# A change to a kernel

A Trainium2 kernel in raw Bass. Each change is traced through the code before it is run; then its result is given, and at the end why.

## The inputs

From the reference program:

~~~python
D_MODEL = 1024
BATCH = 1
SEQ = 256
DEPTH = 2
HEAD_DIM = 64
MOBA_HEADS = 8
MOBA_BLOCK = 256
MOBA_TOPK = 3
MOBA_Q_CHUNK = 32
SSM_D_INNER = D_MODEL
SSM_HEADDIM = 64
SSM_HEADS = SSM_D_INNER // SSM_HEADDIM
SSM_GROUPS = 4
SSM_STATE = 128
SSM_CONV = 4
SSM_CHUNK = 128
DT_MIN = 0.001
DT_MAX = 0.1
A_INIT_MAX = 16.0
DIL_HEADS = D_MODEL // HEAD_DIM
DIL_BRANCHES = ((128, 1), (512, 4), (2048, 16))
DIL_BLOCK = 128
REL_BUCKETS = 32
REL_MAX_DIST = 2048
REL_HEADS = max(MOBA_HEADS, DIL_HEADS)
FFN_DENSE = 2816
N_EXPERTS = 8
MOE_TOPK = 2
FFN_EXPERT = 3584
DEEPNORM_ALPHA = (2.0 * DEPTH) ** 0.25
DEEPNORM_BETA = (8.0 * DEPTH) ** -0.25
LN_EPS = 1e-5
RMS_EPS = 1e-5
N_EVEN = (DEPTH + 1) // 2
N_ODD = DEPTH // 2
MOBA_W = MOBA_HEADS * HEAD_DIM
SSM_BC = SSM_GROUPS * SSM_STATE
SSM_XBC = SSM_D_INNER + 2 * SSM_BC
EVEN_SPLITS = (MOBA_W, 2 * MOBA_W, 3 * MOBA_W, 3 * MOBA_W + SSM_D_INNER, 3 * MOBA_W + SSM_D_INNER + SSM_XBC)
EVEN_MIX = MOBA_W + SSM_D_INNER
~~~

The reference program's inputs, by name, type and shape:

~~~text
x: float32 [1, 256, 1024]
rel_bias: float32 [32, 16]
ln_mix_g: float32 [2, 1024]
ln_mix_b: float32 [2, 1024]
ln_ffn_g: float32 [2, 1024]
ln_ffn_b: float32 [2, 1024]
even_w_in: float32 [1, 1024, 4624]
even_conv_w: float32 [1, 4, 2048]
even_conv_b: float32 [1, 2048]
even_dt_bias: float32 [1, 16]
even_A_log: float32 [1, 16]
even_D: float32 [1, 16]
even_norm_g: float32 [1, 1024]
even_w_out: float32 [1, 1536, 1024]
ffn_w_in: float32 [1, 1024, 5632]
ffn_w_down: float32 [1, 2816, 1024]
odd_w_qkv: float32 [1, 1024, 3072]
odd_w_out: float32 [1, 1024, 1024]
moe_router: float32 [1, 1024, 8]
moe_w_in: float32 [1, 8, 1024, 7168]
moe_w_down: float32 [1, 8, 3584, 1024]
~~~

## The kernel

This version passes the check below. Parts that the changes do not touch are left out, as marked.

~~~python
import math
from contextlib import ExitStack, contextmanager
import numpy as np
import concourse.bass as bass
from concourse import mybir
F32 = mybir.dt.float32
F32R = mybir.dt.float32r
BF16 = mybir.dt.bfloat16
ALU = mybir.AluOpType
ACT = mybir.ActivationFunctionType
AX_X = mybir.AxisListType.X
P = 128
SEQ = 256
D = 1024
TT = SEQ // P
KC = D // P
HD = 64
EH = 8
OH = 16
SH = 16
# ... lines 21 to 24 left out
NE = 8
FE = 3584
BUCKETS = 32
# ... lines 28 to 31 left out
RAW = 6
# ... lines 33 to 38 left out
C_W = 784
def shape_constants():
# ... lines 41 to 50 left out
    hot = np.zeros((BUCKETS + 1, 2, 512), np.float32)
# ... lines 52 to 60 left out
        hot[BUCKETS, 1, col] = math.log(seen) / QSCALE if seen else MASKED
    return c, hot
class Tally:
# ... lines 64 to 66 left out
    def at(self, back=0):
        v = self.n - back
        for i, k in self.loops:
            v = i * k + v
        return v
# ... lines 72 to 77 left out
def rounds(eng, count, steps):
    first = {t: t.n for t in steps}
# ... lines 80 to 91 left out
def trunk(nc, x, rel_bias, ln_mix_g, ln_mix_b, ln_ffn_g, ln_ffn_b, even_w_in, even_conv_w,
# ... lines 93 to 95 left out
    with ExitStack() as ctx:
        def sb(name, shape, dt=F32):
            return ctx.enter_context(nc.sbuf_tensor(name, shape, dt))
        def sem(name):
            return ctx.enter_context(nc.semaphore(name))
# ... lines 101 to 103 left out
        t_hi = sb("t_hi", [P, 12 * SEQ], F32R)
        t_lo = sb("t_lo", [P, 12 * SEQ], F32R)
        aT_hi = sb("aT_hi", [P, 512], F32R)
        aT_lo = sb("aT_lo", [P, 512], F32R)
        xn = sb("xn", [P, TT, D])
        con = sb("con", [P, C_W])
        zt = sb("zt", [P, 512], BF16)
        arena = sb("arena", [P, 17200])
        rel33 = sb("rel33", [BUCKETS + 1, OH])
        pcol = sb("pcol", [P, 80])
        w_dt = sb("w_dt", [P, KC, SH])
        hpar = sb("hpar", [P, 3, SH])
        dts = sb("dts", [P, 8, TT * SH])
        acs = sb("acs", [P, TT, SH])
# ... lines 118 to 125 left out
        rout = sb("rout", [P, KC, NE])
# ... lines 127 to 134 left out
        ident = con[:, C_ID:C_ID + P]
        upper = con[:, C_UP:C_UP + P]
        upper_ones = con[:, C_UP:C_UP + 2 * P]
        ones = con[:, C_ONE:C_ONE + P]
# ... lines 139 to 149 left out
        hot = arena[0:BUCKETS + 1, 12336:12336 + 1024].rearrange("p (l s) -> p l s", l=2)
        crow = arena[0:80, 16432:16560]
        tbs = arena[0:OH, 13360:14384].rearrange("p (l s) -> p l s", l=2)
# ... lines 153 to 161 left out
        F_o = area(0, OH * SEQ).rearrange("p (h s) -> p h s", h=OH)
        qz_o = area(4096, OH * SEQ).rearrange("p (h s) -> p h s", h=OH)
# ... lines 164 to 166 left out
        mix_o = area(4096, TT * D).rearrange("p (t c) -> p t c", t=TT)
        a_sb = area(14336, 512)
        s_sb = area(14848, 512)
        acc = area(0, TT * D).rearrange("p (t c) -> p t c", t=TT)
        Pm = area(2048, TT * P).rearrange("p (t j) -> p t j", t=TT)
# ... lines 172 to 177 stand in the diff
        mT_lo = t_lo[:, :].rearrange("p (c s) -> p c s", c=12)
        xg_hi = t_hi[:, 0:D].rearrange("p (c j) -> p c j", c=KC)
        xg_lo = t_lo[:, 0:D].rearrange("p (c j) -> p c j", c=KC)
        ps = ctx.enter_context(nc.psum_tensor("ps", [P, 8, 512], F32))
        table = nc.dram_tensor("bias_by_distance", [2, OH, 512], F32, kind="Internal").ap()
        raw_in = [sem(f"raw_in{i}") for i in range(RAW)]
        hi_done = sem("hi_done")
# ... lines 185 to 190 stand in the diff
        tab_sb = sem("tab_sb")
        tab_out = sem("tab_out")
        F_in = sem("F_in")
        tr_ps = sem("tr_ps")
        tr_hi = sem("tr_hi")
        tr_lo = sem("tr_lo")
        proj_ps = sem("proj_ps")
# ... lines 198 to 203 stand in the diff
        acs_ps = sem("acs_ps")
        acs_sb = sem("acs_sb")
        s_ps = sem("s_ps")
        neg_max = sem("neg_max")
        p_sb = sem("p_sb")
# ... lines 209 to 248 left out
        sc_add = sem("sc_add")
        zeroed = sem("zeroed")
        done = sem("done")
# ... lines 252 to 266 left out
        def _(sp):
            unit = Tally()
            def load(src, chunks):
                slot = unit.n % RAW
                if unit.started(RAW - 1) and (unit.loops or unit.n >= RAW):
                    sp.wait_ge(lo_done, unit.at(RAW - 1))
# ... lines 273 to 278 stand in the diff
                    load(w_in[:, 4 * half:4 * half + 4, c0:c0 + 512], 4)
            w_o = even_w_out[0].rearrange("(k p) n -> p k n", p=P)
            for u in range(6):
                load(w_o[:, 2 * u:2 * u + 2, :], 2)
            f_in = ffn_w_in[0].rearrange("(k p) n -> p k n", p=P)
            f_dn = ffn_w_down[0].rearrange("(k p) n -> p k n", p=P)
            def ffn_in(c):
                load(f_in[:, :, bass.ds(c, 256)], KC)
                load(f_in[:, :, bass.ds(c + FFN, 256)], KC)
            ffn_in(0)
            with rounds(sp, (FFN_STEPS - 1) // 2, {unit: 6}) as i:
# ... lines 290 to 310 left out
            def all_experts():
                with rounds(sp, NE, {unit: 42}) as e:
                    up_block(e, 0)
                    up_block(e, FE)
                    with rounds(sp, FE_STEPS - 1, {unit: 6}) as f:
# ... lines 316 to 320 left out
            sp.wait_ge(rt_dve, 4)
            with sp.If(sp.value_load(runs[0:1, 0:1], min_val=NE, max_val=NE * ROUNDS) > NE):
                all_experts()
            sp.wait_ge(x_new, 4 * TT)
            sp.dma_start(out[0].rearrange("(t p) c -> p t c", p=P), xn[:, :, :]).then_inc(done, 16)
            sp.wait_ge(done, 16)
        @block.gpsimd
# ... lines 328 to 337 stand in the diff
            pool.dma_start(crow[64:80, :], even_conv_b[0].rearrange("(c p) -> c p", p=P)).then_inc(con_in, 16)
            pool.dma_start(w_dt[:, :, :], even_w_in[0].rearrange("(k p) n -> p k n", p=P)[:, :, 4608:4624]).then_inc(con_in, 16)
            for n, src in enumerate((even_dt_bias, even_A_log, even_D)):
# ... lines 341 to 347 stand in the diff
            pool.dma_start(F_e, bass.AP(table.tensor, table.offset, [[1, P], [512, EH], [1, SEQ]])).then_inc(F_in, 16)
            pool.wait_ge(att_sb, 2)
            pool.dma_start(normg, everywhere(even_norm_g[0], D)).then_inc(par_in, 16)
            pool.wait_ge(mix_sb, 1)
            pool.dma_start(F_o, bass.AP(table.tensor, table.offset + OH * 512, [[1, P], [512, OH], [1, SEQ]])).then_inc(F_in, 16)
            pool.memset(qz_o, 0.0).then_inc(set_up, 1)
# ... lines 354 to 356 left out
            pool.dma_start(rout[:, :, :], moe_router[0].rearrange("(k p) e -> p k e", p=P)).then_inc(con_in, 16)
# ... lines 358 to 362 left out
        def _(act):
            unit = Tally()
            def hi():
                n = unit.n
                turn = 16 * (n // RAW + 1)
                for i, k in unit.loops:
                    turn = i * (16 * k // RAW) + turn
                act.wait_ge(raw_in[n % RAW], turn)
                if unit.loops or n >= CUT:
                    act.wait_ge(w_used, unit.at(CUT - 1))
# ... lines 373 to 379 left out
            def project_evac(n):
# ... lines 381 to 383 left out
                for b in range(2):
                    src = ps[:, 2 * (n % 2) + b, :]
                    if kind == "z":
                        act.activation(zs[:, b, c0 - 1536:c0 - 1024], src, ACT.Silu).then_inc(proj_sb, 1)
                    elif kind == "v":
                        at = c0 - (1024 if even else 2048)
                        act.activation((v_e if even else v_o)[:, b, at:at + 512], src, ACT.Copy).then_inc(proj_sb, 1)
                    elif kind == "k":
                        at = (c0 - (512 if even else 1024)) // P + 2 * b
                        act.activation((kT_e if even else kT_o)[:, at:at + 2, :], src.rearrange("p (c s) -> p c s", c=2), ACT.Copy).then_inc(proj_sb, 1)
                    elif kind == "x":
                        at = (c0 - 2560) // P + 2 * b
                        act.activation(xp[:, at:at + 2, CONV - 1:], src.rearrange("p (c s) -> p c s", c=2), ACT.Copy).then_inc(proj_sb, 1)
                    else:
                        if b == 0:
                            act.wait_ge(set_up, 4 if even else 5)
                        h0 = 2 * (c0 // P + 2 * b)
                        q = qz_e if even else qz_o
                        for s in range(2):
                            rows = slice(HD * s, HD * s + HD)
                            act.activation(q[rows, h0 + s:h0 + s + 3:2, :], src[rows, :].rearrange("p (c s) -> p c s", c=2), ACT.Copy).then_inc(proj_sb, 1)
# ... lines 405 to 408 left out
            def attention(heads, work, first):
                p = work[:, 0:1024].rearrange("p (b s) -> p b s", b=2)
                for g, (t, hs) in enumerate(groups(heads)):
                    act.wait_ge(neg_max, first + g + 1)
                    if g >= 2:
                        act.wait_ge(pT_ps, first + g - 1)
                    w = 512 // len(hs)
                    for m, h in enumerate(hs):
                        act.activation(p[:, g % 2, m * w:(m + 1) * w], ps[:, g % 2, m * w:(m + 1) * w], ACT.Exp,
# ... lines 418 to 423 left out
            for n, (kind, _) in enumerate(EVEN):
                hi()
                hi()
                if n >= 1:
# ... lines 428 to 443 stand in the diff
            for b in range(4):
                act.wait_ge(xs_ps, b + 1)
                act.activation(xs[:, b // 2, 512 * (b % 2):512 * (b % 2) + 512], ps[:, b, :], ACT.Copy).then_inc(xs_sb, 1)
            for h in range(SH):
# ... lines 448 to 450 left out
                act.activation(decay[:, h % 2, :], tmpd[:, h % 2, :], ACT.Exp).then_inc(dec_sb, 1)
            act.wait_ge(dt_dve, 5)
            act.activation(gss[:, 1, :], gss[:, 0, :], ACT.Sqrt).then_inc(dt_act, 1)
# ... lines 454 to 460 left out
            def ffn_silu():
                act.wait_ge(h_ps, h_c.up())
                if a_c.started():
                    act.wait_ge(a_dve, a_c.at())
                a_c.up()
                act.activation(s_sb, ps[:, 4, :], ACT.Silu).then_inc(s_act, 1)
            def ffn_hi(first=False):
                act.wait_ge(a_dve, a_c.at())
                if not first:
                    act.wait_ge(w_used, unit.at(1))
                act.activation(aT_hi[:, :], a_sb, ACT.Copy).then_inc(aT_h, 1)
            def turned():
                act.wait_ge(aT_ps, t_c.up())
                act.activation(aT_hi[:, :], ps[:, 2, :], ACT.Copy).then_inc(aT_h, 1)
# ... lines 475 to 504 left out
            act.activation(l1[:, 5, :], l1[:, 4, :], ACT.Exp).then_inc(rt_act, 1)
# ... lines 506 to 514 left out
            def silu():
                act.wait_ge(h_ps, h_c.up())
                act.wait_ge(a_dve, a_c.at())
# ... lines 518 to 545 left out
        def _(dve):
# ... lines 547 to 549 left out
            def mine(ins):
                ins.then_inc(own_sem[0], 1)
                own.up()
            def settle():
                dve.wait_ge(own_sem[0], own.at())
# ... lines 555 to 566 left out
            def conv(j):
# ... lines 568 to 570 left out
                for k in range(1, CONV):
                    settle()
                    for c in range(4 * j, 4 * j + 4):
                        ins = dve.scalar_tensor_tensor(out=cv[:, c, :], in0=xp[:, c, k:k + SEQ], scalar=pcol[:, 16 * k + c:16 * k + c + 1],
                                                       in1=cv[:, c, :], op0=ALU.mult, op1=ALU.add)
                        if k == CONV - 1 and c == 4 * j + 3:
                            ins.then_inc(conv_raw, 1)
                        else:
                            mine(ins)
            def attention(heads, work, first, banks):
                pT = work[:, 1024:2048].rearrange("p (b s) -> p b s", b=2)
                gs = groups(heads)
                def maxima(g):
                    t, hs = gs[g]
                    dve.wait_ge(s_ps, first + g + 1)
# ... lines 586 to 589 left out
                    dve.tensor_scalar(rneg[:, g % 2, 0:len(hs)], rmx[:, g % 2, 0:len(hs)], -QSCALE, None, ALU.mult).then_inc(neg_max, 1)
                def turned(g):
                    dve.wait_ge(pT_ps, first + g + 1)
                    if g >= 2:
                        dve.wait_ge(pv_ps, first + g - 1)
# ... lines 595 to 608 left out
                dve.wait_ge(pv_ps, first + len(gs))
                mix = mix_e if heads == EH else mix_o
                for t in range(TT):
                    for half in range(heads // 8):
                        dve.tensor_tensor(mix[:, t, 512 * half:512 * half + 512].rearrange("p (h c) -> p h c", h=8),
                                          ps[:, banks + t * (heads // 8) + half, :].rearrange("p (h c) -> p h c", h=8),
                                          rinv[:, t, 8 * half:8 * half + 8].rearrange("p (h o) -> p h o", o=1).to_broadcast([P, 8, HD]),
                                          ALU.mult).then_inc(att_sb, 1)
            def layer_norm(n, parts):
# ... lines 618 to 620 left out
                for t in range(TT):
                    for half in range(2):
                        cols = slice(512 * half, 512 * half + 512)
                        mine(dve.scalar_tensor_tensor(out=xn[:, t, cols], in0=xn[:, t, cols], scalar=ALPHA, in1=parts(t, half),
                                                      op0=ALU.mult, op1=ALU.add))
                settle()
                for t in range(TT):
                    for half in range(2):
                        mine(dve.bn_stats(stat[:, t, half, :], xn[:, t, 512 * half:512 * half + 512]))
# ... lines 630 to 633 left out
                dve.tensor_scalar(rstd[:, :, 0], mv[:, :, 1], EPS, None, ALU.add).then_inc(ln_var, 1)
                dve.wait_ge(ln_sd, n + 1)
                mine(dve.reciprocal(rstd[:, :, 2], rstd[:, :, 1]))
                settle()
                for t in range(TT):
                    mine(dve.tensor_scalar(xn[:, t, :], xn[:, t, :], mv[:, t, 0:1], rstd[:, t, 2:3], ALU.subtract, ALU.mult))
                settle()
                dve.wait_ge(par_in, 16 * (3 + 2 * n))
                for t in range(TT):
                    mine(dve.tensor_tensor(xn[:, t, :], xn[:, t, :], gb[:, 0, :], ALU.mult))
                settle()
# ... lines 645 to 702 stand in the diff
            for t in range(TT):
                dve.wait_ge(xs_sb, 2 * t + 2)
                dve.tensor_tensor(xdt[:, t, :].rearrange("p (h c) -> p h c", h=SH), xs[:, t, :].rearrange("p (h c) -> p h c", h=SH),
                                  per_head(dts[:, 0, SH * t:SH * t + SH]), ALU.mult).then_inc(xdt_sb, 1)
            dve.wait_ge(xdt_sb, 2)
            for t in range(TT):
                mine(dve.tensor_tensor(xs[:, t, :].rearrange("p (h c) -> p h c", h=SH), xs[:, t, :].rearrange("p (h c) -> p h c", h=SH),
                                       per_head(hpar[:, 2, :]), ALU.mult))
            def differences(h):
# ... lines 712 to 715 left out
                dve.tensor_scalar(tmpd[:, h % 2, 0:256], ps[:, b, 0:256], acs[:, 0, h:h + 1], 0.0, ALU.subtract, ALU.min).then_inc(seg_sb, 1)
                dve.tensor_scalar(tmpd[:, h % 2, 256:384], ps[:, b, 128:256], acs[:, 1, h:h + 1], 0.0, ALU.subtract, ALU.min).then_inc(seg_sb, 1)
            def masked_cb(g):
# ... lines 719 to 722 left out
                dve.tensor_tensor(cbm[:, g % 2, 0:128], ps[:, b, 0:128], upper, ALU.mult).then_inc(cb_sb, 1)
                dve.tensor_copy(cbm[:, g % 2, 128:256], ps[:, b, 128:256]).then_inc(cb_sb, 1)
                dve.tensor_tensor(cbm[:, g % 2, 256:384], ps[:, b, 256:384], upper, ALU.mult).then_inc(cb_sb, 1)
            differences(0)
            for h in range(SH):
                if h % 4 == 0:
                    masked_cb(h // 4)
                if h + 1 < SH:
# ... lines 731 to 733 left out
                dve.tensor_tensor(decay[:, h % 2, :], decay[:, h % 2, :], cbm[:, (h // 4) % 2, :], ALU.mult).then_inc(m_sb, 1)
            dve.wait_ge(y_ps, SH)
            settle()
            for t in range(TT):
                for half in range(2):
                    cols = slice(512 + 512 * half, 1024 + 512 * half)
                    mine(dve.tensor_tensor(mix_e[:, t, cols], ps[:, 2 * t + half, :], xs[:, t, 512 * half:512 * half + 512], ALU.add))
            settle()
            for t in range(TT):
                mine(dve.tensor_tensor(mix_e[:, t, 512:1536], mix_e[:, t, 512:1536], zs[:, t, :], ALU.mult))
            settle()
            gw = D // SG
            for t in range(TT):
                mine(dve.tensor_tensor(xs[:, t, :], mix_e[:, t, 512:1536], mix_e[:, t, 512:1536], ALU.mult))
            settle()
            mine(dve.tensor_reduce(gss[:, 2, :], xs.rearrange("p t (g c) -> p (t g) c", g=SG), AX_X, ALU.add))
            settle()
            dve.tensor_scalar(gss[:, 0, :], gss[:, 2, :], 1.0 / gw, EPS, ALU.mult, ALU.add).then_inc(dt_dve, 2)
            dve.wait_ge(dt_act, 4)
            mine(dve.reciprocal(gss[:, 2, :], gss[:, 1, :]))
            settle()
            for t in range(TT):
                y = mix_e[:, t, 512:1536].rearrange("p (g c) -> p g c", g=SG)
                mine(dve.tensor_tensor(y, y, gss[:, 2, SG * t:SG * t + SG].rearrange("p (g o) -> p g o", o=1).to_broadcast([P, SG, gw]), ALU.mult))
            settle()
            dve.wait_ge(par_in, 16)
            mine(dve.tensor_tensor(mix_e[:, 0, 512:1536], mix_e[:, 0, 512:1536], normg, ALU.mult))
            mine(dve.tensor_tensor(mix_e[:, 1, 512:1536], mix_e[:, 1, 512:1536], normg, ALU.mult))
            settle()
            dve.tensor_copy(rtm[:, 0, :], rneg[:, 0, :]).then_inc(mix_sb, 1)
            transposed_lo(1)
            for _ in range(3):
                lo()
            dve.wait_ge(wout_ps, 1)
# ... lines 768 to 773 stand in the diff
                dve.wait_ge(h_ps, h_c.up())
                dve.tensor_tensor(a_sb, s_sb, ps[:, 5, :], ALU.mult).then_inc(a_dve, 1)
            def act_lo(src):
                dve.wait_ge(aT_h, t_c.up())
                dve.tensor_tensor(aT_lo[:, :], src, aT_hi[:, :].bitcast(F32), ALU.subtract).then_inc(aT_l, 1)
# ... lines 779 to 797 left out
            attention(OH, work_o, len(groups(EH)), 4)
# ... lines 799 to 829 left out
            dve.tensor_tensor(l1[:, 4, :], l1[:, 1, :], l1[:, 0, :], ALU.subtract).then_inc(rt_dve, 1)
# ... lines 831 to 854 left out
            dve.tensor_scalar(runs[:, :], l1[0:1, 0, 1:2], float(NE), None, ALU.add).then_inc(rt_dve, 1)
            dve.wait_ge(rt_dve, 4)
            def select():
                for t in range(TT):
                    dve.tensor_scalar(Pm[:, t, :], jrow, rot[:, 0, t:t + 1], None, ALU.is_equal).then_inc(pm_sb, 1)
# ... lines 860 to 866 left out
            ga_c, y_c, sc_c, mt_c, sa_c = Tally(), Tally(), Tally(), Tally(), Tally()
            def gathered():
                for b in range(2):
                    dve.wait_ge(xg_h, ga_c.up())
                    dve.tensor_tensor(xg_lo[:, 4 * b:4 * b + 4, :].rearrange("p c j -> p (c j)"), ps[:, 6 + b, :],
                                      xg_hi[:, 4 * b:4 * b + 4, :].rearrange("p c j -> p (c j)").bitcast(F32), ALU.subtract).then_inc(xg_l, 1)
            def out_parts():
                dve.wait_ge(yh, y_c.up(2))
                for b in range(2):
                    dve.scalar_tensor_tensor(out=y_lo[:, 512 * b:512 * b + 512], in0=ps[:, 4 + b, :], scalar=cj[:, 0:1],
                                             in1=y_hi[:, 512 * b:512 * b + 512].bitcast(F32), op0=ALU.mult, op1=ALU.subtract).then_inc(yl, 1)
            def add_back():
                for t in range(TT):
                    for half in range(2):
                        dve.wait_ge(sc_ps, sc_c.up())
                        a = acc[:, t, 512 * half:512 * half + 512]
                        dve.tensor_tensor(a, a, ps[:, SC_BANKS[2 * t + half], :], ALU.add).then_inc(sc_add, 1)
            def gate():
                dve.wait_ge(s_act, s_c.up())
                dve.wait_ge(h_ps, h_c.up(2))
                dve.tensor_tensor(a_sb, s_sb, ps[:, 1, :], ALU.mult).then_inc(a_dve, 1)
# ... lines 888 to 893 left out
            n_runs = dve.value_load(runs[0:1, 0:1], min_val=NE, max_val=NE * ROUNDS)
            with rounds(dve, n_runs, {unit: 42, s_c: FE_STEPS, h_c: 2 * FE_STEPS, t_c: FE_STEPS, ga_c: 2, y_c: 2, sc_c: 4, mt_c: 1, own: 4}):
                lo()
                lo()
# ... lines 898 to 907 stand in the diff
                dve.tensor_copy(cj[:, :], ps[:, 3, SEQ:SEQ + 1]).then_inc(pmT_sb, 1)
                turn_round()
                select()
                with rounds(dve, FE_STEPS - 1, {unit: 6, s_c: 1, h_c: 2, t_c: 1}):
# ... lines 912 to 922 left out
            add_back()
            dve.wait_ge(sc_add, n_runs * 4 + 4)
            layer_norm(3, lambda t, half: acc[:, t, 512 * half:512 * half + 512])
        @block.tensor
        def _(pe):
            unit = Tally()
            def arrive():
                slot = unit.n % CUT
                unit.up()
                pe.wait_ge(lo_done, unit.at())
                return slot
            def mm(o, a, b, start=False):
                return pe.matmul(o, a, b, start=start, stop=True, skip_group_check=True)
            def mm3(o, a_hi, a_lo, b_hi, b_lo, start=False):
                mm(o, a_hi, b_hi, start)
                mm(o, a_hi, b_lo)
                return mm(o, a_lo, b_hi)
            def turn_parts(n, src):
                for j, b in enumerate(TR_BANKS[n]):
                    if j >= 4:
                        pe.wait_ge(tr_lo, TR_BEFORE[n] + j - 3)
                    for c in range(2):
                        for t in range(TT):
                            col = (2 * j + c) * P
                            ins = pe.transpose(ps[:, b, c * SEQ + t * P:c * SEQ + t * P + P], src[:, t, col:col + P], ident)
                    ins.then_inc(tr_ps, 1)
            def project(n):
# ... lines 950 to 953 left out
                for half in range(2):
                    slot = arrive()
                    w = [a[:, slot, :].rearrange("p (k n) -> p k n", k=4) for a in (w_hi, w_lo)]
                    for j in range(4 if kind in TRANSPOSED else 2):
                        for k in range(4):
                            kc = 4 * half + k
                            if kind in TRANSPOSED:
                                o = ps[:, b0 + j // 2, (j % 2) * SEQ:(j % 2) * SEQ + SEQ]
                                cols = slice(j * P, j * P + P)
                                ins = mm3(o, w[0][:, k, cols], w[1][:, k, cols], xT_hi[:, kc, :], xT_lo[:, kc, :],
                                          start=(kc == 0 and j % 2 == 0))
                            else:
                                toks = slice(j * P, j * P + P)
                                ins = mm3(ps[:, b0 + j, :], xT_hi[:, kc, toks], xT_lo[:, kc, toks], w[0][:, k, :], w[1][:, k, :], start=(kc == 0))
                    ins.then_inc(w_used, 1)
                mm(ps[:, b0, 0:2], zt[:, 0:P], zt[:, 0:2]).then_inc(proj_ps, 1)
            def attention(heads, first, work, banks):
# ... lines 971 to 981 left out
                def logits(g):
# ... lines 983 to 988 left out
                    for m, h in enumerate(hs):
                        ins = mm(o[:, m * w:(m + 1) * w], q[:, h, t * P:t * P + P], k[:, h // 2, 0:w])
                    ins.then_inc(s_ps, 1)
                def turn(g):
                    pe.wait_ge(p_sb, exps[g])
                    if g >= 2:
                        pe.wait_ge(pT_sb, first + g - 1)
                    for j in range(4):
                        ins = pe.transpose(ps[:, 2 + g % 2, j * P:j * P + P], p[:, g % 2, j * P:j * P + P], ident)
                    ins.then_inc(pT_ps, 1)
                def values(g):
                    t, hs = gs[g]
                    pe.wait_ge(pT_sb, first + g + 1)
                    for m, h in enumerate(hs):
                        b = banks + t * (heads // 8) + h // 8
                        for kc in range(t + 1):
                            j = m * (t + 1) + kc
                            ins = mm(ps[:, b, (h % 8) * HD:(h % 8) * HD + HD], pT[:, g % 2, j * P:j * P + P],
                                     v[:, kc, h * HD:h * HD + HD], start=(h % 8 == 0 and kc == 0))
                    ins.then_inc(pv_ps, 1)
                logits(0)
                for g in range(len(gs)):
                    if g + 1 < len(gs):
                        logits(g + 1)
                    turn(g)
# ... lines 1014 to 1016 left out
            def project_out(n, chunks, banks):
                for _ in range(chunks // 2):
                    slot = arrive()
                    w = [a[:, slot, :].rearrange("p (k n) -> p k n", k=2) for a in (w_hi, w_lo)]
                    for k in range(2):
                        kc = project_out.kc
                        project_out.kc += 1
                        for t in range(TT):
                            for half in range(2):
                                cols = slice(512 * half, 512 * half + 512)
                                toks = slice(t * P, t * P + P)
                                ins = mm3(ps[:, banks + 2 * t + half, :], mT_hi[:, kc, toks], mT_lo[:, kc, toks], w[0][:, k, cols], w[1][:, k, cols],
# ... lines 1029 to 1054 stand in the diff
            pe.wait_ge(conv_act, 4)
            pe.wait_ge(pT_sb, len(groups(EH)))
            for b in range(4):
                for c in range(4):
                    ins = pe.transpose(ps[:, b, c * P:c * P + P], cv[:, 4 * (b % 2) + c, (b // 2) * P:(b // 2) * P + P], ident)
                ins.then_inc(xs_ps, 1)
            pe.wait_ge(acs_sb, 1)
            pe.wait_ge(att_sb, 2)
            def sums(h):
# ... lines 1064 to 1066 left out
                mm(ps[:, b, 0:256], dts[:, 1, h:h + 1].to_broadcast([P, P]), upper_ones, start=True)
                mm(ps[:, b, 128:256], dts[:, 1, SH + h:SH + h + 1].to_broadcast([P, P]), upper).then_inc(seg_ps, 1)
            def group_cb(g):
# ... lines 1070 to 1072 left out
                mm(ps[:, 6 + g % 2, 0:256], B[:, 0:P], C, start=True)
                mm(ps[:, 6 + g % 2, 256:384], B[:, P:SEQ], C[:, P:SEQ]).then_inc(cb_ps, 1)
# ... lines 1075 to 1077 left out
            for h in range(SH):
# ... lines 1079 to 1089 left out
                mm(ps[:, 2 + h // 8, col:col + HD], M[:, 2 * P:3 * P], xh[1]).then_inc(y_ps, 1)
# ... lines 1091 to 1103 left out
            def ffn_up():
                if a_c.started():
                    pe.wait_ge(a_dve, a_c.at())
                a_c.up()
                for bank in (4, 5):
                    slot = arrive()
                    w = [a[:, slot, :].rearrange("p (k n) -> p k n", k=KC) for a in (w_hi, w_lo)]
                    for j in range(2):
                        cols = slice(j * P, j * P + P)
                        for kc in range(KC):
                            ins = mm3(ps[:, bank, j * SEQ:j * SEQ + SEQ], w[0][:, kc, cols], w[1][:, kc, cols], xT_hi[:, kc, :], xT_lo[:, kc, :],
                                      start=(j == 0 and kc == 0))
                    ins.then_inc(w_used, 1)
                mm(ps[:, 4, 0:2], zt[:, 0:P], zt[:, 0:2]).then_inc(h_ps, 1)
            def ffn_down():
# ... lines 1119 to 1121 left out
                for k in range(2):
                    for t in range(TT):
                        toks = slice(k * SEQ + t * P, k * SEQ + t * P + P)
                        for half in range(2):
                            cols = slice(512 * half, 512 * half + 512)
                            ins = mm3(ps[:, 2 * t + half, :], aT_hi[:, toks], aT_lo[:, toks], w[0][:, k, cols], w[1][:, k, cols])
                ins.then_inc(w_used, 1)
# ... lines 1129 to 1134 left out
            mm(ps[:, 0, 0:2], zt[:, 0:P], zt[:, 0:2]).then_inc(wout_ps, 1)
            pe.wait_ge(x_new, 2 * TT)
            turn_parts(3, xn)
# ... lines 1138 to 1142 left out
            attention(OH, len(groups(EH)), work_o, 4)
            pe.wait_ge(att_sb, 2 + 4)
            turn_parts(4, mix_o)
            pe.wait_ge(tr_lo, TR_BEFORE[5])
            project_out.kc = 0
            project_out(2, 8, 4)
# ... lines 1149 to 1160 stand in the diff
            mm(ps[:, 5, NE:2 * NE], ones, lg[:, 7, 0:NE])
            mm(ps[:, 5, NE:2 * NE], strict, lg[:, 7, NE:2 * NE])
            mm(ps[:, 5, 2 * NE:3 * NE], ones, lg[:, 7, 0:NE])
            mm(ps[:, 5, 2 * NE:3 * NE], ones, lg[:, 7, NE:2 * NE]).then_inc(rt_ps, 1)
            pm_c, xg_c, y_c, pt_c, sa_c, se_c = Tally(), Tally(), Tally(), Tally(), Tally(), Tally()
            def gather():
                pe.wait_ge(pm_sb, pm_c.up(2))
                for b in range(2):
                    for c in range(4):
                        kc = 4 * b + c
                        for t in range(TT):
                            ins = mm(ps[:, 6 + b, c * P:c * P + P], xn[:, t, kc * P:kc * P + P], Pm[:, t, :], start=(t == 0))
                    ins.then_inc(ga_ps, 1)
            def up(bank):
                for half in range(2):
                    slot = arrive()
                    w = [a[:, slot, :].rearrange("p (k n) -> p k n", k=4) for a in (w_hi, w_lo)]
                    for k in range(4):
                        kc = 4 * half + k
                        ins = mm3(ps[:, bank, :], xg_hi[:, kc, :], xg_lo[:, kc, :], w[0][:, k, :], w[1][:, k, :], start=(kc == 0))
                    ins.then_inc(w_used, 1)
                mm(ps[:, bank, 0:2], zt[:, 0:P], zt[:, 0:2]).then_inc(h_ps, 1)
            def turn():
                pe.wait_ge(a_dve, a_c.at())
                for c in range(4):
                    ins = pe.transpose(ps[:, 2, c * P:c * P + P], a_sb[:, c * P:c * P + P], ident)
                ins.then_inc(aT_ps, 1)
            def down():
                pe.wait_ge(aT_l, t_c.up())
                for u in range(2):
                    slot = arrive()
                    w = [a[:, slot, :].rearrange("p (k n) -> p k n", k=2) for a in (w_hi, w_lo)]
                    for k in range(2):
                        rows = slice((2 * u + k) * P, (2 * u + k) * P + P)
                        for half in range(2):
                            cols = slice(512 * half, 512 * half + 512)
                            ins = mm3(ps[:, 4 + half, :], aT_hi[:, rows], aT_lo[:, rows], w[0][:, k, cols], w[1][:, k, cols])
                    ins.then_inc(w_used, 1)
            def scatter():
                pe.wait_ge(yl, y_c.up(2))
# ... lines 1201 to 1216 stand in the diff
            mm(ps[:, 5, :], zt[:, 0:P], zt[:, :], start=True).then_inc(down_ps, 1)
            gather()
# ... lines 1219 to 1235 stand in the diff
                    turn()
                pe.wait_ge(pmT_sb, pt_c.up(2))
                gather()
# ... lines 1239 to 1245 stand in the diff
_OUTS = [((1, SEQ, D), "float32")]
def kernel(**inputs):
    import numpy as _np
    import concourse.bacc as _bacc
    from concourse import mybir as _mybir
# ... lines 1251 to 1254 left out
    named += list(zip(("const", "hot"), shape_constants()))
# ... lines 1256 to 1263 left out
~~~

## The check

Each version is built for the chip and then run in the instruction-level simulator with its race detector on. The run must end, and the outputs must be finite and agree with the reference within bounds. A version can fail by a data race, a semaphore race, a deadlock, NaN or inf, wrong values, a read of memory that it has not written, or a refusal by the build. The simulator fills memory that was never written with NaN and refuses most reads of bytes that still belong to an earlier tile.

## Change 1, to the kernel above

~~~diff
--- before.py
+++ after.py
@@ -172,6 +172,8 @@
         y_hi = t_hi[:, 1024:2048]
         y_lo = t_lo[:, 1024:2048]
         PmT = t_hi[:, 2048:2048 + SEQ]
+        r_hi = t_hi[:, 2304:2304 + KC * NE]
+        r_lo = t_lo[:, 2304:2304 + KC * NE]
         xT_hi = t_hi[:, 0:KC * SEQ].rearrange("p (c s) -> p c s", c=KC)
         xT_lo = t_lo[:, 0:KC * SEQ].rearrange("p (c s) -> p c s", c=KC)
         mT_hi = t_hi[:, :].rearrange("p (c s) -> p c s", c=12)
@@ -185,6 +187,7 @@
         lo_done = sem("lo_done")
         w_used = sem("w_used")
         con_in = sem("con_in")
+        x_in = sem("x_in")
         par_in = sem("par_in")
         set_up = sem("set_up")
         tab_ps = sem("tab_ps")
@@ -198,6 +201,8 @@
         proj_sb = sem("proj_sb")
         conv_raw = sem("conv_raw")
         conv_act = sem("conv_act")
+        wdt_cut = sem("wdt_cut")
+        rout_cut = sem("rout_cut")
         dt_ps = sem("dt_ps")
         dt_dve = sem("dt_dve")
         dt_act = sem("dt_act")
@@ -273,6 +278,8 @@
                 dst = raw[:, slot, :].rearrange("p (k n) -> p k n", k=chunks)
                 sp.dma_start(dst, src).then_inc(raw_in[slot], 16)
                 unit.up()
+            sp.dma_start(con[:, :], const_in[:, :]).then_inc(x_in, 16)
+            sp.dma_start(xn[:, :, :], x[0].rearrange("(t p) c -> p t c", p=P)).then_inc(x_in, 16)
             w_in = even_w_in[0].rearrange("(k p) n -> p k n", p=P)
             for _, c0 in EVEN:
                 for half in range(2):
@@ -328,10 +335,9 @@
         def _(pool):
             def everywhere(src, n):
                 return bass.AP(src.tensor, src.offset, [[0, P], [1, n]])
-            pool.dma_start(con[:, :], const_in[:, :]).then_inc(con_in, 16)
-            pool.dma_start(xn[:, :, :], x[0].rearrange("(t p) c -> p t c", p=P)).then_inc(con_in, 16)
+            pool.memset(zt[:, :], 0.0).then_inc(set_up, 1)
             pool.memset(rel33[:, :], 1.0).then_inc(set_up, 1)
-            pool.wait_ge(set_up, 1)
+            pool.wait_ge(set_up, 2)
             pool.dma_start(rel33[0:BUCKETS, :], rel_bias[:, :]).then_inc(con_in, 16)
             pool.dma_start(hot, hot_in[:, :, :]).then_inc(con_in, 16)
             pool.dma_start(crow[0:64, :], even_conv_w[0].rearrange("k (c p) -> (k c) p", p=P)).then_inc(con_in, 16)
@@ -341,7 +347,6 @@
                 pool.dma_start(hpar[:, n, :], everywhere(src[0], SH)).then_inc(con_in, 16)
             pool.memset(qz_e, 0.0).then_inc(set_up, 1)
             pool.memset(xp, 0.0).then_inc(set_up, 1)
-            pool.memset(zt[:, :], 0.0).then_inc(set_up, 1)
             pool.wait_ge(tab_sb, 2)
             pool.dma_start(table.rearrange("l h s -> h l s"), tbs).then_inc(tab_out, 16)
             pool.wait_ge(tab_out, 16)
@@ -428,16 +433,18 @@
                     if n == 6:
                         act.wait_ge(set_up, 4)
                     project_evac(n - 1)
+                if n == 3:
+                    act.wait_ge(dt_dve, 1)
+                    act.activation(dts[:, 2, :], dts[:, 1, :], ACT.Exp).then_inc(dt_act, 1)
+                    act.activation(hpar[:, 1, :], hpar[:, 1, :], ACT.Exp).then_inc(dt_act, 1)
+                if n == 4:
+                    act.wait_ge(dt_dve, 2)
+                    act.activation(dts[:, 4, :], dts[:, 3, :], ACT.Ln).then_inc(dt_act, 1)
                 if n >= 8:
                     silu_conv(n - 8)
             project_evac(len(EVEN) - 1)
             for j in range(1, 4):
                 silu_conv(j)
-            act.wait_ge(dt_dve, 1)
-            act.activation(dts[:, 2, :], dts[:, 1, :], ACT.Exp).then_inc(dt_act, 1)
-            act.activation(hpar[:, 1, :], hpar[:, 1, :], ACT.Exp).then_inc(dt_act, 1)
-            act.wait_ge(dt_dve, 2)
-            act.activation(dts[:, 4, :], dts[:, 3, :], ACT.Ln).then_inc(dt_act, 1)
             attention(EH, work_e, 0)
             for _ in range(CUT):
                 hi()
@@ -645,58 +652,74 @@
                 for t in range(TT):
                     dve.tensor_tensor(xn[:, t, :], xn[:, t, :], gb[:, 1, :], ALU.add).then_inc(x_new, 1)
             EXPS_EVEN = sum(len(hs) for _, hs in groups(EH))
-            dve.wait_ge(tab_ps, 1)
-            dve.tensor_copy(tbs, ps[0:OH, 0:2, :]).then_inc(tab_sb, 1)
-            dve.tensor_copy(pcol[:, :], ps[:, 2, 0:80]).then_inc(tab_sb, 1)
+            def softplus_a():
+                dve.wait_ge(dt_ps, 1)
+                mine(dve.tensor_tensor(dts[:, 0, :].rearrange("p (t h) -> p t h", t=TT), ps[:, 4, 0:TT * SH].rearrange("p (t h) -> p t h", t=TT),
+                                       hpar[:, 0:1, :].to_broadcast([P, TT, SH]), ALU.add))
+                settle()
+                mine(dve.tensor_scalar(dts[:, 1, :], dts[:, 0, :], -1.0, None, ALU.mult))
+                settle()
+                dve.tensor_tensor(dts[:, 1, :], dts[:, 0, :], dts[:, 1, :], ALU.min).then_inc(dt_dve, 1)
+            def softplus_b():
+                dve.wait_ge(dt_act, 2)
+                dve.tensor_scalar(dts[:, 3, :], dts[:, 2, :], 1.0, None, ALU.add).then_inc(dt_dve, 1)
+            def softplus_c():
+                dve.wait_ge(dt_dve, 2)
+                mine(dve.tensor_scalar(dts[:, 5, :], dts[:, 3, :], 1.0, None, ALU.subtract))
+                settle()
+                mine(dve.tensor_scalar(dts[:, 6, :], dts[:, 5, :], 0.0, None, ALU.is_equal))
+                mine(dve.tensor_scalar(dts[:, 5, :], dts[:, 5, :], 1e-30, None, ALU.max))
+                settle()
+                mine(dve.reciprocal(dts[:, 7, :], dts[:, 5, :]))
+                mine(dve.tensor_tensor(dts[:, 6, :], dts[:, 6, :], dts[:, 2, :], ALU.mult))
+                settle()
+                mine(dve.tensor_tensor(dts[:, 7, :], dts[:, 7, :], dts[:, 2, :], ALU.mult))
+                settle()
+                dve.wait_ge(dt_act, 3)
+                mine(dve.tensor_tensor(dts[:, 7, :], dts[:, 7, :], dts[:, 4, :], ALU.mult))
+                settle()
+                mine(dve.tensor_tensor(dts[:, 7, :], dts[:, 7, :], dts[:, 6, :], ALU.add))
+                settle()
+                mine(dve.tensor_scalar(dts[:, 0, :], dts[:, 0, :], 0.0, None, ALU.max))
+                settle()
+                mine(dve.tensor_tensor(dts[:, 0, :], dts[:, 0, :], dts[:, 7, :], ALU.add))
+                settle()
+                mine(dve.tensor_tensor(dts[:, 1, :].rearrange("p (t h) -> p t h", t=TT), dts[:, 0, :].rearrange("p (t h) -> p t h", t=TT),
+                                       hpar[:, 1:2, :].to_broadcast([P, TT, SH]), ALU.mult))
+                settle()
+                dve.tensor_scalar(dts[:, 1, :], dts[:, 1, :], -1.0, None, ALU.mult).then_inc(dt_dve, 1)
+            def small_parts(src, at_hi, at_lo, done):
+                dve.tensor_copy(at_hi, src).then_inc(done, 1)
+                dve.wait_ge(done, 1)
+                dve.tensor_tensor(at_lo, src, at_hi.bitcast(F32), ALU.subtract).then_inc(done, 1)
             transposed_lo(0)
             for n in range(len(EVEN)):
                 lo()
                 lo()
+                if n == 0:
+                    dve.wait_ge(con_in, 128)
+                    small_parts(w_dt[:, :, :].rearrange("p k h -> p (k h)"), aT_hi[:, 0:KC * SH], aT_lo[:, 0:KC * SH], wdt_cut)
+                if n == 2:
+                    dve.wait_ge(tab_ps, 1)
+                    dve.tensor_copy(tbs, ps[0:OH, 6:8, :]).then_inc(tab_sb, 1)
+                    dve.tensor_copy(pcol[:, :], ps[:, 5, 0:80]).then_inc(tab_sb, 1)
+                if n == 3:
+                    softplus_a()
+                if n == 4:
+                    softplus_b()
+                if n == 5:
+                    softplus_c()
                 if n >= 7:
                     if n == 7:
                         dve.wait_ge(tab_sb, 2)
+                        dve.wait_ge(acs_ps, 1)
+                        dve.tensor_copy(acs[:, :, :].rearrange("p t h -> p (t h)"), ps[:, 5, 0:TT * SH]).then_inc(acs_sb, 1)
                     conv(n - 7)
             conv(2)
             conv(3)
-            dve.wait_ge(dt_ps, 1)
-            dve.wait_ge(con_in, 160)
-            mine(dve.tensor_tensor(dts[:, 0, :].rearrange("p (t h) -> p t h", t=TT), ps[:, 4, 0:TT * SH].rearrange("p (t h) -> p t h", t=TT),
-                                   hpar[:, 0:1, :].to_broadcast([P, TT, SH]), ALU.add))
-            settle()
-            mine(dve.tensor_scalar(dts[:, 1, :], dts[:, 0, :], -1.0, None, ALU.mult))
-            settle()
-            dve.tensor_tensor(dts[:, 1, :], dts[:, 0, :], dts[:, 1, :], ALU.min).then_inc(dt_dve, 1)
-            dve.wait_ge(dt_act, 2)
-            dve.tensor_scalar(dts[:, 3, :], dts[:, 2, :], 1.0, None, ALU.add).then_inc(dt_dve, 1)
-            dve.wait_ge(dt_dve, 2)
-            mine(dve.tensor_scalar(dts[:, 5, :], dts[:, 3, :], 1.0, None, ALU.subtract))
-            settle()
-            mine(dve.tensor_scalar(dts[:, 6, :], dts[:, 5, :], 0.0, None, ALU.is_equal))
-            mine(dve.tensor_scalar(dts[:, 5, :], dts[:, 5, :], 1e-30, None, ALU.max))
-            settle()
-            mine(dve.reciprocal(dts[:, 7, :], dts[:, 5, :]))
-            mine(dve.tensor_tensor(dts[:, 6, :], dts[:, 6, :], dts[:, 2, :], ALU.mult))
-            settle()
-            mine(dve.tensor_tensor(dts[:, 7, :], dts[:, 7, :], dts[:, 2, :], ALU.mult))
-            settle()
-            dve.wait_ge(dt_act, 3)
-            mine(dve.tensor_tensor(dts[:, 7, :], dts[:, 7, :], dts[:, 4, :], ALU.mult))
-            settle()
-            mine(dve.tensor_tensor(dts[:, 7, :], dts[:, 7, :], dts[:, 6, :], ALU.add))
-            settle()
-            mine(dve.tensor_scalar(dts[:, 0, :], dts[:, 0, :], 0.0, None, ALU.max))
-            settle()
-            mine(dve.tensor_tensor(dts[:, 0, :], dts[:, 0, :], dts[:, 7, :], ALU.add))
-            settle()
-            mine(dve.tensor_tensor(dts[:, 1, :].rearrange("p (t h) -> p t h", t=TT), dts[:, 0, :].rearrange("p (t h) -> p t h", t=TT),
-                                   hpar[:, 1:2, :].to_broadcast([P, TT, SH]), ALU.mult))
-            settle()
-            dve.tensor_scalar(dts[:, 1, :], dts[:, 1, :], -1.0, None, ALU.mult).then_inc(dt_dve, 1)
             attention(EH, work_e, 0, 6)
             for _ in range(CUT):
                 lo()
-            dve.wait_ge(acs_ps, 1)
-            dve.tensor_copy(acs[:, :, :].rearrange("p t h -> p (t h)"), ps[:, 5, 0:TT * SH]).then_inc(acs_sb, 1)
             dve.wait_ge(acs_sb, 1)
             def per_head(a):
                 return a.rearrange("p (h o) -> p h o", o=1).to_broadcast([P, SH, HD])
@@ -768,6 +791,8 @@
             layer_norm(0, lambda t, half: ps[:, OUT_BANKS[0] + 2 * t + half, :])
             lo()
             transposed_lo(2)
+            dve.wait_ge(con_in, 144)
+            small_parts(rout[:, :, :].rearrange("p k e -> p (k e)"), r_hi, r_lo, rout_cut)
             h_c, s_c, t_c = Tally(), Tally(), Tally()
             def ffn_gate():
                 dve.wait_ge(s_act, s_c.up())
@@ -898,10 +923,10 @@
                 out_parts()
                 lo()
                 lo()
+                add_back()
                 lo()
                 gate()
                 lo()
-                add_back()
                 act_lo(ps[:, 2, :])
                 dve.wait_ge(pmT_ps, mt_c.up())
                 dve.tensor_copy(PmT, ps[:, 3, 0:SEQ]).then_inc(pmT_sb, 1)
@@ -1029,26 +1054,37 @@
                                           start=(kc == 0))
                     ins.then_inc(w_used, 1)
                 mm(ps[:, banks, 0:2], zt[:, 0:P], zt[:, 0:2]).then_inc(wout_ps, 1)
-            pe.wait_ge(con_in, 160)
-            for l in range(2):
-                mm(ps[0:OH, l, :], rel33[:, :], hot[:, l, :], start=True)
-            pe.transpose(ps[:, 2, 0:80], crow, ident[0:80, 0:80]).then_inc(tab_ps, 1)
+            def tables():
+                pe.wait_ge(con_in, 128)
+                pe.wait_ge(set_up, 2)
+                for l in range(2):
+                    mm(ps[0:OH, 6 + l, :], rel33[:, :], hot[:, l, :], start=True)
+                pe.transpose(ps[:, 5, 0:80], crow, ident[0:80, 0:80]).then_inc(tab_ps, 1)
+                pe.wait_ge(wdt_cut, 2)
+                w = [a[:, 0:KC * SH].rearrange("p (k h) -> p k h", k=KC) for a in (aT_hi, aT_lo)]
+                for t in range(TT):
+                    for kc in range(KC):
+                        toks = slice(t * P, t * P + P)
+                        ins = mm3(ps[:, 4, t * SH:t * SH + SH], xT_hi[:, kc, toks], xT_lo[:, kc, toks], w[0][:, kc, :], w[1][:, kc, :],
+                                  start=(t == 0 and kc == 0))
+                ins.then_inc(dt_ps, 1)
+            def running_sums():
+                pe.wait_ge(dt_dve, 3)
+                mm(ps[:, 5, 0:SH], upper, dts[:, 1, 0:SH], start=True)
+                mm(ps[:, 5, SH:2 * SH], ones, dts[:, 1, 0:SH])
+                mm(ps[:, 5, SH:2 * SH], upper, dts[:, 1, SH:2 * SH]).then_inc(acs_ps, 1)
+            pe.wait_ge(set_up, 1)
+            pe.wait_ge(x_in, 32)
             turn_parts(0, xn)
-            pe.wait_ge(tab_sb, 2)
-            pe.wait_ge(set_up, 4)
             pe.wait_ge(tr_lo, TR_BEFORE[1])
             for n in range(len(EVEN)):
                 project(n)
-            for t in range(TT):
-                for kc in range(KC):
-                    for part in (xT_hi, xT_lo):
-                        ins = mm(ps[:, 4, t * SH:t * SH + SH], part[:, kc, t * P:t * P + P].bitcast(F32), w_dt[:, kc, :],
-                                 start=(t == 0 and kc == 0 and part is xT_hi))
-            ins.then_inc(dt_ps, 1)
-            pe.wait_ge(dt_dve, 3)
-            mm(ps[:, 5, 0:SH], upper, dts[:, 1, 0:SH], start=True)
-            mm(ps[:, 5, SH:2 * SH], ones, dts[:, 1, 0:SH])
-            mm(ps[:, 5, SH:2 * SH], upper, dts[:, 1, SH:2 * SH]).then_inc(acs_ps, 1)
+                if n == 1:
+                    tables()
+                if n == 6:
+                    running_sums()
+            pe.wait_ge(tab_sb, 2)
+            pe.wait_ge(set_up, 4)
             pe.wait_ge(proj_sb, pieces_by[len(EVEN) - 1])
             pe.wait_ge(F_in, 16)
             attention(EH, 0, work_e, 6)
@@ -1149,12 +1185,13 @@
             pe.wait_ge(x_new, 3 * TT)
             turn_parts(5, xn)
             pe.wait_ge(tr_lo, TR_BEFORE[6])
-            pe.wait_ge(con_in, 176)
+            pe.wait_ge(rout_cut, 2)
             for t in range(TT):
                 for kc in range(KC):
-                    for part in (xT_hi, xT_lo):
-                        ins = mm(ps[:, 4, t * NE:t * NE + NE], part[:, kc, t * P:t * P + P].bitcast(F32), rout[:, kc, :],
-                                 start=(t == 0 and kc == 0 and part is xT_hi))
+                    toks = slice(t * P, t * P + P)
+                    cols = slice(kc * NE, kc * NE + NE)
+                    ins = mm3(ps[:, 4, t * NE:t * NE + NE], xT_hi[:, kc, toks], xT_lo[:, kc, toks], r_hi[:, cols], r_lo[:, cols],
+                              start=(t == 0 and kc == 0))
             ins.then_inc(rt_ps, 1)
             pe.wait_ge(rt_dve, 2)
             mm(ps[:, 5, 0:NE], strict, lg[:, 7, 0:NE], start=True)
@@ -1201,16 +1238,18 @@
                 for t in range(TT):
                     for half in range(2):
                         n = 2 * t + half
-                        if n == 3:
-                            pe.wait_ge(sc_add, sa_c.at() + 1)
                         cols = slice(512 * half, 512 * half + 512)
                         mm(ps[:, SC_BANKS[n], :], PmT[:, t * P:t * P + P], y_hi[:, cols], start=True)
                         mm(ps[:, SC_BANKS[n], :], PmT[:, t * P:t * P + P], y_lo[:, cols]).then_inc(sc_ps, 1)
                 sa_c.up(4)
-            def gate_up():
+            def gate_up(first=False):
                 pe.wait_ge(a_dve, a_c.at())
                 a_c.up()
                 up(0)
+                if first:
+                    scatter()
+                    for b in range(2):
+                        mm(ps[:, 4 + b, :], zt[:, 0:P], zt[:, :], start=True)
                 up(1)
             pe.wait_ge(rt_dve, 4)
             mm(ps[:, 4, :], zt[:, 0:P], zt[:, :], start=True)
@@ -1219,17 +1258,14 @@
             n_runs = pe.value_load(runs[0:1, 0:1], min_val=NE, max_val=NE * ROUNDS)
             with rounds(pe, n_runs, {unit: 42, pm_c: 2, xg_c: 2, y_c: 2, sa_c: 4, t_c: FE_STEPS, a_c: FE_STEPS, pt_c: 2}):
                 pe.wait_ge(xg_l, xg_c.up(2))
-                gate_up()
-                scatter()
-                for b in range(2):
-                    mm(ps[:, 4 + b, :], zt[:, 0:P], zt[:, :], start=True)
-                turn()
+                gate_up(first=True)
                 pe.wait_ge(sc_add, sa_c.at())
                 for t in range(TT):
                     pe.transpose(ps[:, 3, t * P:t * P + P], Pm[:, t, :], ident)
                 for t in range(TT):
                     ins = mm(ps[:, 3, SEQ:SEQ + 1], Pm[:, t, :], rot[:, 0, 2 + t:3 + t], start=(t == 0))
                 ins.then_inc(pmT_ps, 1)
+                turn()
                 with rounds(pe, FE_STEPS - 1, {unit: 6, t_c: 1, a_c: 1}):
                     gate_up()
                     down()
@@ -1239,7 +1275,7 @@
                 down()
                 mm(ps[:, 4, 0:2], zt[:, 0:P], zt[:, 0:2]).then_inc(down_ps, 1)
             scatter()
-SC_BANKS = [6, 7, 3, 6]
+SC_BANKS = [6, 7, 3, 2]
 _INS = ["x", "rel_bias", "ln_mix_g", "ln_mix_b", "ln_ffn_g", "ln_ffn_b", "even_w_in", "even_conv_w",
         "even_conv_b", "even_dt_bias", "even_A_log", "even_D", "even_norm_g", "even_w_out",
         "ffn_w_in", "ffn_w_down", "odd_w_qkv", "odd_w_out", "moe_router", "moe_w_in", "moe_w_down"]
~~~

### Trace

**Step 1. Hunks in order.**
- Views `r_hi`/`r_lo` are added at columns 2304:2368 of `t_hi`/`t_lo`.
- Semaphores `x_in`, `wdt_cut` and `rout_cut` are added.
- `con` and `xn` loads move from pool (`con_in`) to sp (`x_in`).
- The `zt` memset moves first on pool, and pool's wait becomes `set_up` 2.
- ACT: the Exp pair moves to n == 3 and the Ln to n == 4.
- DVE: table copies move to n == 2 (banks 6, 7, 5), softplus to n == 3, 4, 5, and the `acs` copy to n == 7. `small_parts` cuts `w_dt` into `aT_hi`/`aT_lo` and `rout` into `r_hi`/`r_lo`.
- DVE expert round: `add_back` moves before the fifth `lo()`.
- PE: `tables()` runs after `project(1)` and `running_sums()` after `project(6)`. The dt and router products use `mm3`.
- PE experts: `scatter` and the zeroing of banks 4, 5 move between `up(0)` and `up(1)`; `turn` follows the Pm transposes; `SC_BANKS[3]` goes from 6 to 2, and the wait inside scatter is dropped.

**Step 2. Start-up counts.** Pool's `con_in` DMAs are now rel33, hot, two crow, `w_dt` and three hpar: 8 × 16 = 128. `rout` makes 144. The waits are 128 (DVE n == 0, PE tables) and 144. The ninth DMA follows `pool.wait_ge(mix_sb, 1)`, far behind both 128 waits, so it cannot help meet them. `x_in` gets two DMAs, and PE waits for 32, the full total. `set_up` runs zt 1, rel33 2, qz_e 3, xp 4, qz_o 5. ACT's 4 and 5 still name the right memsets. rel33's DMA waits for 2, which includes its memset.

**Step 3. Can `zt`, `con` or `xn` be read early?** PE's first `zt` read is the end of `project(0)`, after `pe.wait_ge(set_up, 1)`. Each Pool core takes instructions in order, so count 1 means the zt memset. PE holds `x_in` 32 before the transposes with `ident`. The printed DVE readers of `xn` and `upper` come after PE signals such as `tab_ps`, so they inherit that order.

**Step 4. Banks at the front.** `project` uses banks 2*(n%2)+b, which are 0 to 3. `tables` writes 6, 7, 5 and then 4. The first transposes were evacuated under `pe.wait_ge(tr_lo, TR_BEFORE[1])`. DVE reads 6:8 and 5 after `tab_ps`, while PE may be writing bank 4 only. `running_sums` writes bank 5 after `dt_dve` 3; the `pcol` read of bank 5 is several DVE instructions earlier, and that queue is strict FIFO. The even attention writes 6 and 7 behind `pe.wait_ge(tab_sb, 2)`. Later sums wait for `acs_sb` 1. No two engines meet in a bank.

**Step 5. Does the interleaving deadlock?**
- n = 0: DVE does lo 0, 1, waits `con_in` 128, and raises `wdt_cut` to 2. It needs nothing from PE beyond the transposes.
- n = 1: DVE lo 2, 3. PE finishes `project(1)`, raises `tab_ps`, finds `wdt_cut` at 2, and raises `dt_ps`.
- n = 2: DVE lo 4, 5, then `tab_ps`, already reachable.
- n = 3: ACT hi 6, 7, evac 2 (`project(2)` needs lo 4, 5, done), then waits `dt_dve` 1. DVE does lo 6, 7 and softplus_a on `dt_ps`, giving 1. ACT raises `dt_act` to 2.
- n = 4: ACT hi 8, 9, evac 3, waits `dt_dve` 2. DVE lo 8, 9, then softplus_b on `dt_act` 2 gives it. Ln makes `dt_act` 3.
- n = 5: softplus_c waits for 3 and raises `dt_dve` to 3.
- n = 6: PE after `project(6)` finds 3 and raises `acs_ps`.
- n = 7: DVE waits `acs_ps` after lo 14, 15.
Every wait points to an earlier trip. Later counts `dt_dve` 5 and `dt_act` 4 are unchanged.

**Step 6. Arena bytes.** hot (12336:13360), tbs (13360:14384) and crow used to be consumed before `project(0)`; now evacuations 0 and 1 may run beside their reads. Do the targets overlap? The placements are left out. The even sizes F 2048, qz 2048, kT 1024, v 1024, zs 2048 and xp 16 × 259 = 4144 add up to 12336, exactly where hot begins. That fits the targets of evacuations 0 and 1 lying below hot. `cv` is written only from n == 7, after DVE's own wait on `tab_ps`. Whether the tbs DMA is ordered before `conv(1)` depends on unprinted lines; the change does not remove a `tab_out` wait.

**Step 7. `aT_hi`/`aT_lo` as scratch.** `w_dt` is 8 × 16 = 128 columns of 512. The high copy signals 1, DVE waits for it, the low part signals 2, and PE waits for 2. The next writer is `ffn_hi(first=True)` behind `a_dve`, which follows DVE's `dt_ps` wait. All PE reads are therefore over.

**Step 8. `r_hi`/`r_lo`.** The even mix has 12 chunks, so mT covers 0:3072 and does include 2304. `small_parts` follows `dve.wait_ge(wout_ps, 1)`, raised after the project_out matmuls, so PE has finished with it. Does anything overwrite 2304:2368 before the router? xT covers 0:2048; mix_o has 8 chunks, also 0:2048; PmT is 2048:2304. Nothing printed touches it. `rout`'s DMA comes after three unprinted pool lines; its printed predecessors wait only for `mix_sb`, which precedes this point.

**Step 9. Numerics of `mm3`.** Both operands are F32R, and `start` is set only on the first matmul of bank 4. Its bits clear for the whole bank, so t = 1's columns overwrite first and accumulate afterwards. The dropped lo × lo term is the same as everywhere else. The Trainium skill does not give a minimum width for F32R; 16 and 8 columns are regular slices.

**Step 10. Expert round, order.** PE: up(0), scatter (waits `yl`), zero 4, 5, up(1), wait `sc_add`, Pm into bank 3, turn. DVE: lo lo, out_parts, lo lo, add_back, lo, gate, lo, act_lo. Scatter's `yl` needs `yh`; ACT's lines are unprinted, but DVE already required `yh` before the third lo, hence before up(1). Moving scatter earlier adds no dependence on a later unit. add_back needs `sc_ps` from scatter, which no longer waits inside. gate needs `h_ps` from up(1), which needs lo 2, 3, already done. turn waits on gate; DVE's act_lo comes after gate. The order closes without a cycle.

**Step 11. Bank 2 double use.** Scatter's fourth output takes bank 2. From round two on, the previous readers of bank 2 are `turned` and `act_lo(ps[:, 2, :])`, finished because `down` waited `aT_l`. This round's `turn` overwrites bank 2 only after `pe.wait_ge(sc_add, sa_c.at())`, which is 4 in round one and 8 in round two, so add_back has read it. Bank 3 is protected by that wait and by `pmT_sb`; 6 and 7 by `xg_l`. Zeroing 4, 5 follows `yl`. up(1) writes bank 1 while add_back reads 6, 7, 3, 2. The final scatter follows `down`, so bank 2 is free there as well. PmT is rewritten after `pmT_ps`, behind all scatter reads.

**Step 12. Weighing.** No fault follows from the printed lines. The riskiest new access is the scatter into bank 2 ahead of `turn`, closed by `pe.wait_ge(sc_add, sa_c.at())` placed before the Pm transposes. The remaining doubt lies in the unprinted arena placements and ACT's round. The forecast is a pass.

Verdict before the run: it passes the check (chance of passing: 83 in 100).

### Result

The version passed the check.

## Why change 1 passed

A near version failed with a data race:

~~~text
RaceCondition: Single-core race (core 0)
READ(zt) without proper synchronization with prior op WRITE(zt) which is Pool instruction #16, but this READ is only synchronized with Pool instructions through #4.
Prior Instruction I-516 :  PL Memset out=[dt.bfloat16@zt_set:[[512, 128], [1, 512]]] mode=Const constant=0  update:S[set_up]++1
Current Instruction I-2240 :  PE Matmult out=[dt.float32@ps_set:[[4096, 128], [1, 2]]] in=[dt.bfloat16@zt_set:[[512, 128], [1, 2]], dt.bfloat16@zt_set:[[512, 128], [1, 128]]] start_tensor_calc=False stop_tensor_calc=True tile_size=(128, 128) tile_position=(0, 0)  update:S[proj_ps]++1
  Fil
~~~

From that version to this one:

~~~diff
--- before.py
+++ after.py
@@ -336,6 +336,7 @@
             def everywhere(src, n):
                 return bass.AP(src.tensor, src.offset, [[0, P], [1, n]])
+            pool.memset(zt[:, :], 0.0).then_inc(set_up, 1)
             pool.memset(rel33[:, :], 1.0).then_inc(set_up, 1)
-            pool.wait_ge(set_up, 1)
+            pool.wait_ge(set_up, 2)
             pool.dma_start(rel33[0:BUCKETS, :], rel_bias[:, :]).then_inc(con_in, 16)
             pool.dma_start(hot, hot_in[:, :, :]).then_inc(con_in, 16)
@@ -347,5 +348,4 @@
             pool.memset(qz_e, 0.0).then_inc(set_up, 1)
             pool.memset(xp, 0.0).then_inc(set_up, 1)
-            pool.memset(zt[:, :], 0.0).then_inc(set_up, 1)
             pool.wait_ge(tab_sb, 2)
             pool.dma_start(table.rearrange("l h s -> h l s"), tbs).then_inc(tab_out, 16)
@@ -1057,5 +1057,5 @@
             def tables():
                 pe.wait_ge(con_in, 128)
-                pe.wait_ge(set_up, 1)
+                pe.wait_ge(set_up, 2)
                 for l in range(2):
                     mm(ps[0:OH, 6 + l, :], rel33[:, :], hot[:, l, :], start=True)
@@ -1074,4 +1074,5 @@
                 mm(ps[:, 5, SH:2 * SH], ones, dts[:, 1, 0:SH])
                 mm(ps[:, 5, SH:2 * SH], upper, dts[:, 1, SH:2 * SH]).then_inc(acs_ps, 1)
+            pe.wait_ge(set_up, 1)
             pe.wait_ge(x_in, 32)
             turn_parts(0, xn)
~~~

The easiest break was `zt`. Every `project(n)` ends with `mm(ps[:, b0, 0:2], zt[:, 0:P], zt[:, 0:2])`. The kernel before the change held PE at `pe.wait_ge(set_up, 4)` ahead of the projections, and the `zt` memset was the fourth increment. Change 1 moves that wait behind the projection loop.

This version makes the `zt` memset pool's first increment and puts `pe.wait_ge(set_up, 1)` before `turn_parts(0, xn)`, so all projections follow it. rel33's memset is now the second, so pool's own wait and the one in `tables()` both become 2.

In the near version the `zt` memset was the fourth increment. PE had no `set_up` wait before project(0), and only `pe.wait_ge(set_up, 1)` in `tables()`, which rel33's memset met. The message pairs exactly these: WRITE(zt), Pool #16, updating `set_up`, against a PE Matmult reading `zt` and updating `proj_ps`, ordered only through Pool #4. It does not say which projection.

The deciding rule is in the code and the message: where a reader is ordered only by a wait on the semaphore that the producer increments, that wait must reach the count that includes the producer's own increment. The GPSIMD page agrees that completion gates what waits on the instruction's semaphore.

On a chip. No chip run of this version is shown, and a pass in the simulator leaves that open.

The trace in hindsight. The forecast was right. Step 3 decided it, by placing the first `zt` read at the end of `project(0)` behind `pe.wait_ge(set_up, 1)`; step 2's count of the memsets supports it.

Step 8 is false in "its printed predecessors wait only for `mix_sb`": pool also waits for `tab_sb` 2, `tab_out` 16 and `att_sb` 2 before the `rout` load. DVE raises `tab_sb` 2 and `att_sb` 2 before `mix_sb` 1, and `tab_out` comes from pool's own DMA, so the closure stands.

Step 4 is false in "PE may be writing bank 4 only": after `tables()` PE can go on to `project(2)`, whose units DVE has cut before it copies the tables, and that writes banks 0 and 1. Those are not banks 5 to 7, so its conclusion stands. Step 5 is false in "Every wait points to an earlier trip": at n == 3 and n == 4 ACT waits for the `dt_dve` count that DVE raises in the same trip. The order it lists still has no cycle.

Step 6 guessed the arena placements from a sum (12336, recounted correct). It is also false that `tbs` used to be consumed before `project(0)`: PE waited for `tab_sb` 2, which says that `tbs` was written, and not for `tab_out`, the end of the DMA that reads it. Steps 7, 8 and 10 leaned on left-out lines: the `ffn_hi` call, three pool lines, ACT's round. The pass settles these doubts for the simulator only. Step 12 ranked bank 2 as riskiest, while the near run failed on `zt`.

To carry over. When a change moves a wait on a shared set-up semaphore behind some readers, list each buffer that the old count covered, find its first reader, and check that an earlier wait reaches the count of that buffer's own memset, renumbering the other waits if the memsets are reordered.
